# A change to a kernel

A Trainium2 kernel in raw Bass. Each change is traced through the code before it is run; then its result is given, and at the end why.

## The inputs

From the reference program:

~~~python
D_MODEL = 1024
BATCH = 1
SEQ = 256
DEPTH = 1
GLA_HEADS = 4
GLA_DK = D_MODEL // 8
GLA_DV = D_MODEL // 4
GLA_LOWRANK = 16
GLA_GATE_NORM = 16.0
GLA_CHUNK = 64
MOBA_HEADS = 8
MOBA_HD = D_MODEL // 8
MOBA_BLOCK = 256
MOBA_TOPK = 3
MOBA_Q_CHUNK = 16
ROPE_THETA = 500000.0
ROPE_DIM = MOBA_HD // 4
PEER_HEADS = 8
PEER_NKEYS = 128
PEER_N_EXPERTS = PEER_NKEYS * PEER_NKEYS
PEER_DKEY = 256
PEER_TOPK = 16
PEER_TOKEN_CHUNK = 128
DEEPNORM_ALPHA = (2.0 * DEPTH) ** 0.25
DEEPNORM_BETA = (8.0 * DEPTH) ** -0.25
LN_EPS = 1e-5
RMS_EPS = 1e-6
NEG_INF = -1e30
GLA_QK_W = GLA_HEADS * GLA_DK
GLA_V_W = GLA_HEADS * GLA_DV
MOBA_W = MOBA_HEADS * MOBA_HD
IN_SPLITS = (GLA_QK_W, GLA_QK_W, GLA_V_W, GLA_V_W, GLA_LOWRANK, MOBA_W, MOBA_W, MOBA_W, D_MODEL, D_MODEL)
IN_IS_VALUE = (False, False, True, False, False, False, False, True, False, False)
IN_WIDTH = sum(IN_SPLITS)
IN_SPLIT_POINTS = tuple(int(v) for v in np.cumsum(IN_SPLITS)[:-1])
def setup_inputs(seed: int = 0) -> dict:
    key = jax.random.key(seed)
    ks = jax.random.split(key, 16)
    f32 = jnp.float32
    def nrm(k, shape, s):
        return jax.random.normal(k, shape, f32) * s
    col_scale = jnp.concatenate([jnp.full((w,), DEEPNORM_BETA if is_v else 1.0, f32)
                                 for w, is_v in zip(IN_SPLITS, IN_IS_VALUE)])
    return {
        "x": nrm(ks[0], (BATCH, SEQ, D_MODEL), 1.0),
        "w_in": nrm(ks[1], (DEPTH, D_MODEL, IN_WIDTH), D_MODEL ** -0.5) * col_scale,
        "gla_w_decay": nrm(ks[2], (DEPTH, GLA_LOWRANK, GLA_QK_W), GLA_LOWRANK ** -0.5),
        "gla_b_decay": nrm(ks[3], (DEPTH, GLA_QK_W), 0.1),
        "gla_norm_g": 1.0 + nrm(ks[4], (DEPTH, GLA_DV), 0.02),
        "w_out": nrm(ks[5], (DEPTH, D_MODEL, D_MODEL), D_MODEL ** -0.5 * DEEPNORM_BETA),
        "ln1_g": 1.0 + nrm(ks[6], (DEPTH, D_MODEL), 0.02),
        "ln1_b": nrm(ks[7], (DEPTH, D_MODEL), 0.02),
        "peer_w_q": nrm(ks[8], (DEPTH, D_MODEL, PEER_HEADS * PEER_DKEY), D_MODEL ** -0.5),
        "peer_sub_keys": nrm(ks[9], (DEPTH, 2, PEER_NKEYS, PEER_DKEY // 2), (PEER_DKEY // 2) ** -0.5),
        "peer_u": nrm(ks[10], (DEPTH, PEER_N_EXPERTS, D_MODEL), D_MODEL ** -0.5),
        "peer_v": nrm(ks[11], (DEPTH, PEER_N_EXPERTS, D_MODEL), DEEPNORM_BETA),
        "ln2_g": 1.0 + nrm(ks[12], (DEPTH, D_MODEL), 0.02),
        "ln2_b": nrm(ks[13], (DEPTH, D_MODEL), 0.02),
    }
def setup_inputs(seed=0):
    import zlib
    import numpy as np
    out = dict(_drawn_inputs(seed))
    spreads = {}
    factors = {'gla_norm_g': 3.701, 'ln2_g': 2.89, 'ln2_b': 2.747}
    for name, (base, spread) in spreads.items():
        noise = np.random.default_rng([zlib.crc32(name.encode()), seed]).standard_normal(out[name].shape)
        drawn = base * np.exp(spread * noise) if base else spread * noise
        out[name] = __import__('jax').numpy.asarray(drawn.astype(out[name].dtype))
    for name, factor in factors.items():
        out[name] = (out[name] * factor).astype(out[name].dtype)
    return out
~~~

## The kernel

This version passes the check below. Parts that the changes do not touch are left out, as marked.

~~~python
import numpy as np
import concourse.bass as bass
from concourse import mybir
from concourse.alu_op_type import AluOpType as ALU
F32 = mybir.dt.float32
F32R = mybir.dt.float32r
BF16 = mybir.dt.bfloat16
U32 = mybir.dt.uint32
ACT = mybir.ActivationFunctionType
AX = mybir.AxisListType
P = 128
SEQ, D = 256, 1024
NT = SEQ // P
KC = D // P
W = 1024
NS = 4
AHEAD = NS - 1
GH, GDK, GDV, GLR, GC = 4, D // 8, D // 4, 16, 64
NCH = SEQ // GC
GATE_NORM = 16.0
MH, HD = 8, D // 8
# ... lines 22 to 27 left out
CW = 512
ORDER = (("q_b", 1024), ("k_b", 1024), ("v_b", 1024), ("q_a", 512), ("k_a", 512),
         ("v_a", 1024), ("r_a", 1024), ("gate_b", 1024), ("gate_a", 1024))
WIDTH_IN = (("q_a", 512), ("k_a", 512), ("v_a", 1024), ("r_a", 1024), ("lr", 16), ("q_b", 1024),
            ("k_b", 1024), ("v_b", 1024), ("gate_a", 1024), ("gate_b", 1024))
AT = {}
_o = 0
for _n, _w in ORDER:
    AT[_n] = _o
    _o += _w
PW = _o
NCHUNK = PW // CW
TILES_IN = NCHUNK * 4
TILES_OUT = D // P
# ... lines 42 to 44 left out
T_OUT = TILES_IN
T_Q = T_OUT + TILES_OUT
T_U = T_Q + TILES_Q
T_V = T_U + TILES_U
T_END = T_V + TILES_V
DVE_COLS = 3 * W // 4
LOOPED = 6
HEADS = 4 * LOOPED
HEAD_STEPS = dict(transposes=0, qk_copy=1, scores=2, maxima=3, exp=4, probs=5, probs_copy=6,
                  output=7, normalize=8)
GLA_TP, GLA_QK, GLA_WITHIN, GLA_COPIES = 47, (48, 49), 51, 52
# ... lines 56 to 67 stand in the diff
        self.first, self.i, self.per = first, i, per
        self.slot = first % NS
    def plus(self, n):
        return Tile(self.first + n, self.i, self.per)
    def number(self, add=0):
        return self.first + add if self.i is None else self.i * self.per + (self.first + add)
    def round(self, times=1, add=0):
        r = self.first // NS * times + add
        return r if self.i is None else self.i * (self.per // NS * times) + r
class Chain:
# ... lines 78 to 94 left out
    def do(self, ins):
        self.step(ins)
        self.wait()
# ... lines 98 to 100 left out
def hold(eng, sem, value, spare):
    eng.wait_ge(sem, value)
    eng.sem_inc(spare, 1)
def layer(nc, x, xT, w_lr, w_tiles_in, w_tiles_out, w_tiles_q, w_tiles_u, w_tiles_v, w_decay,
# ... lines 105 to 107 left out
    def place(name, shape, dt=F32, alias=None):
        size = int(np.prod(shape[1:])) * (2 if dt is BF16 else 4)
        offset = at[0] if alias is None else alias
        t = nc.alloc_sbuf_tensor_at(name, shape, dt, offset=offset)
        if alias is None:
            at[0] += (size + 31) // 32 * 32
        return t
    ring_at = at[0]
    raw = place("raw", [P, NS, W])
    wlo = place("wlo", [P, NS, W], F32R, alias=ring_at)
    whi = place("whi", [P, NS, W], F32R)
    act_at = at[0]
    ahi = place("ahi", [P, KC, SEQ], F32R)
    alo = place("alo", [P, KC, SEQ], F32R)
    hot_size = BLK * P * 4
    hot_i = [place(f"hot_i{b}", [P, BLK, P], alias=act_at + b * hot_size) for b in range(2)]
    hot_j = [place(f"hot_j{b}", [P, BLK, P], alias=act_at + (2 + b) * hot_size) for b in range(2)]
    xt = place("xt", [P, NT, D])
    ident = place("ident", [P, P])
    keys = place("keys", [P, 2, NK])
    iota = place("iota", [P, P])
# ... lines 129 to 134 stand in the diff
    xraw_at = at[0]
    xraw = place("xraw", [P, KC, SEQ])
    rope_t = place("rope_t", [P, 4, 2 * MH, HALF])
    state = place("state", [P, NCH - 1, GH, GDV], alias=xraw_at)
    g1b = place("g1b", [P, D])
    b1b = place("b1b", [P, D])
# ... lines 141 to 149 left out
    scan_mask = place("scan_mask", [P, SEQ])
# ... lines 151 to 153 left out
    wlr = place("wlr", [P, KC, GLR])
    lrT = place("lrT", [GLR, SEQ])
    wdec = place("wdec", [GLR, GH * GDK])
# ... lines 157 to 195 left out
    hhi = place("hhi", [P, NS, SEQ], F32R)
    hlo = place("hlo", [P, NS, SEQ], F32R)
    g2b = place("g2b", [P, D])
    b2b = place("b2b", [P, D])
    assert at[0] <= nc.sbuf_usable_end, at[0]
    ps = nc.alloc_psum_tensor("ps", [P, 8, CW], F32)
    HID = (2, 3, 4, 5)
    Y_BANKS = (4, 5, 2, 3)
    DS_BANKS = ((4, 5), (6, 7), (4, 5))
    OUTB = (6, 7, 0, 1)
    names = ("raw_full0 raw_full1 raw_full2 raw_full3 in_xT0 in_xT1 in_xT2 in_xT3 in_lr in_x in_small in_ln1 in_ln2 hi_ready "
# ... lines 207 to 214 stand in the diff
    class s:
        pass
    raw_full = [S[f"raw_full{n}"] for n in range(NS)]
    in_xT = [S[f"in_xT{n}"] for n in range(NS)]
    block = nc.Block()
    block.__enter__()
# ... lines 221 to 223 left out
    def _(sp):
        def load(tile, src, wait=True):
            if wait:
                sp.wait_ge(S["tiles_used"], tile.number(1 - NS))
            sp.dma_start(raw[:, tile.slot, :], src).then_inc(raw_full[tile.slot], 16)
        for k in range(NS):
            sp.dma_start(xraw[:, 2 * k:2 * k + 2, :], xT[:, 2 * k:2 * k + 2, :]).then_inc(in_xT[k], 16)
            load(Tile(k), w_tiles_in[k, :, :], wait=False)
        sp.dma_start(wlr[:, :, :], w_lr).then_inc(S["in_lr"], 16)
        for dst, src in ((wdec[:, :], w_decay), (bdec[:, :], b_decay), (rope_c[:, :, :], cos),
                         (rope_s[:, :, :], sin), (keys[:, :, :], keysT),
                         (gnorm[:, :], norm_g.to_broadcast([P, GDV]))):
            sp.dma_start(dst, src).then_inc(S["in_small"], 16)
        for first, n, src, skip in ((0, TILES_IN, w_tiles_in, 1), (T_OUT, TILES_OUT, w_tiles_out, 0),
                                    (T_Q, TILES_Q, w_tiles_q, 0), (T_U, TILES_U, w_tiles_u, 0),
                                    (T_V, TILES_V, w_tiles_v, 0)):
# ... lines 240 to 249 stand in the diff
    def _(pool):
        own = Chain(pool, S["pool_own"], S["spare"])
        def split_lo(tile):
            pool.wait_ge(S["hi_ready"], tile.number(1))
            pool.tensor_tensor(wlo[:, tile.slot, DVE_COLS:], raw[:, tile.slot, DVE_COLS:],
                               whi[:, tile.slot, DVE_COLS:].bitcast(F32), ALU.subtract)\
                .then_inc(S["lo_ready_pool"], 1)
        for m in range(AHEAD):
# ... lines 258 to 263 left out
        own.do(pool.iota(iota[:, :], [[1, P]], base=0, channel_multiplier=0,
                         allow_small_or_imprecise_dtypes=True))
        own.step(pool.memset(scan_mask[:, :].rearrange("p (c t) -> p c t", t=GC)[:, :, 0:1], 0.0))
        own.step(pool.affine_select(out=ident[:, :], in_=ident[:, :], compare_op=ALU.not_equal, fill=1.0,
                                    base=0, pattern=[[-1, P]], channel_multiplier=1))
# ... lines 269 to 272 left out
        own.do(pool.affine_select(out=chunk_mask[:, :], in_=chunk_mask[:, :], compare_op=ALU.is_ge,
                                  fill=0.0, base=0, pattern=[[1, P]], channel_multiplier=-1))
        own.do(pool.memset(chunk_mask[0:GC, GC:P], 0.0))
        pool.sem_inc(S["consts"], 1)
        for m in range(4):
            split_lo(Tile(m + AHEAD))
        pool.dma_start(xt[:, :, :], x.rearrange("(t p) d -> p t d", p=P)).then_inc(S["in_x"], 16)
        pool.dma_start(g1b[:, :], ln1_g.to_broadcast([P, D])).then_inc(S["in_ln1"], 16)
        pool.dma_start(b1b[:, :], ln1_b.to_broadcast([P, D])).then_inc(S["in_ln1"], 16)
        with pool.Fori(1, LOOPED - 2) as i:
            for k in range(4):
                split_lo(Tile(k, i, 4).plus(AHEAD))
        def rope():
            pool.wait_ge(S["in_small"], 96)
            for t in range(NT):
                pool.wait_ge(S[("evac_act", "evac_dve")[t]], 4)
                heads = proj[:, t, 0:2 * D].rearrange("p (h d) -> p h d", d=HD)
# ... lines 290 to 292 left out
                for n, (a, b) in enumerate(((x1, c), (x2, sn), (x1, sn), (x2, c))):
                    own.step(pool.tensor_tensor(rope_t[:, n, :, :], a, b, ALU.mult))
                    if n % 2:
                        yield
                own.wait()
                own.step(pool.tensor_tensor(x1, rope_t[:, 0, :, :], rope_t[:, 1, :, :], ALU.subtract))
                own.do(pool.tensor_tensor(x2, rope_t[:, 2, :, :], rope_t[:, 3, :, :], ALU.add))
                yield
        stretches = rope()
        for m in range(4 * (LOOPED - 2), 4 * LOOPED):
# ... lines 303 to 309 stand in the diff
                    pool.wait_ge(S["gates_f"], 1)
                    r = proj[:, t, AT["r_a"]:AT["r_a"] + D].rearrange("p (h v) -> p h v", v=GDV)
                    pool.tensor_tensor(r, r, gnorm[:, None, :].to_broadcast([P, GH, GDV]), ALU.mult)\
                        .then_inc(S["gates_p"], 1)
                if m == TIMES_GATE_B[t]:
                    pool.wait_ge(S["gates_f"], 2)
                    pool.wait_ge(S["mo_out"], MH)
# ... lines 317 to 325 stand in the diff
                split_lo(Tile(T_Q + k, i, NS).plus(AHEAD))
        def scale_j(n, b, i=None):
            if i is None:
                pool.wait_ge(S["hot_ready"], n + 1)
                if n >= HOTS:
                    pool.wait_ge(S["g_done"], n + 1 - HOTS)
# ... lines 332 to 336 left out
            pool.tensor_tensor(hot_j[b % HOTS][:, 0:POOL_TOKS, :],
                               raw_j[b % HOTS][:, :, 0:POOL_TOKS].rearrange("p j n -> p n j"),
                               g[:, :, None].to_broadcast([P, POOL_TOKS, P]), ALU.mult)\
                .then_inc(S["j_scaled"], 1)
        pool.wait_ge(S["selT_done"], 1)
        pool.wait_ge(S["tiles_used"], T_V)
        for n in range(GB):
            scale_j(n, n)
        with pool.Fori(1, SEQ // BLK // GB) as i:
            for b in range(GB):
                scale_j(None, b, i)
        pool.wait_ge(S["g_used"], SEQ // 8)
        pool.dma_start(g2b[:, :], ln2_g.to_broadcast([P, D])).then_inc(S["in_ln2"], 16)
        pool.dma_start(b2b[:, :], ln2_b.to_broadcast([P, D])).then_inc(S["in_ln2"], 16)
        with pool.Fori(0, TILES_V // NS - 1) as i:
# ... lines 352 to 357 stand in the diff
        def split_hi(tile):
            act.wait_ge(raw_full[tile.slot], tile.round(16, 16))
            act.activation(whi[:, tile.slot, :], raw[:, tile.slot, :], ACT.Copy)\
                .then_inc(S["hi_ready"], 1)
        def evac(c, bank, dst, reg):
            if reg:
                spare_hold(act, S["tiles_used"], c)
            else:
                act.wait_ge(S["tiles_used"], c)
            act.activation(dst, ps[:, bank, :], ACT.Copy).then_inc(S["evac_act"], 1)
        for k in range(NS):
            act.wait_ge(in_xT[k], 16)
            act.activation(ahi[:, 2 * k:2 * k + 2, :], xraw[:, 2 * k:2 * k + 2, :], ACT.Copy)\
                .then_inc(S["act_split_hi"], 1)
            if k < AHEAD:
                split_hi(Tile(k))
        for k in range(8):
# ... lines 375 to 382 stand in the diff
                split_hi(tile.plus(AHEAD))
                if k % 4 == 3:
                    evac(tile.number(1), 2 * (k // 4), proj[:, 0, bass.ds((i * 2 + k // 4) * CW, CW)], True)
        act.wait_ge(S["z_read"], 1)
        z, l = gla[0][:, :, :, :], gla[1][:, :, :, :]
        own.do(act.activation(l, z, ACT.Abs))
        own.do(act.activation(l, l, ACT.Exp, scale=-1.0))
        act.activation(l, l, ACT.Ln, bias=1.0).then_inc(S["gl_l"], 1)
# ... lines 391 to 396 stand in the diff
            if h is not None:
                act.wait_ge(S["mo_max"], h + 1)
                for t, (a, b) in enumerate(((0, P), (P, 3 * P))):
                    act.activation(probs[:, h % 2, a:b], masked[:, h % 2, a:b], ACT.Exp,
                                   bias=nmax[:, h % 2, t:t + 1], scale=scale,
                                   accum_out=rowsum[:, h % 4, t:t + 1]).then_inc(S["mo_exp"], 1)
            h = head_at("qk_copy", m)
            if h is not None:
                act.wait_ge(S["mo_tp"], h + 1)
                act.activation(qk[:, h % 2, :], ps[:, 4, :], ACT.Copy).then_inc(S["mo_qk"], 1)
            if m == SILU:
                act.wait_ge(S["evac_dve"], 12)
                act.wait_ge(S["evac_act"], 12)
                v = proj[:, :, AT["r_a"]:AT["r_a"] + D]
                own.do(act.activation(v, v, ACT.Silu))
                act.sem_inc(S["gates_f"], 1)
            if m == GLA_COPIES:
                act.wait_ge(S["gl_mm"], 1)
                for t in range(NT):
                    act.activation(ksT[:, t, :, :].rearrange("p h d -> p (h d)"), ps[:, 4 + t, :], ACT.Copy)\
                        .then_inc(S["gl_ks"], 1)
            if m == GATE_B:
                act.wait_ge(S["evac_dve"], 14)
                act.wait_ge(S["evac_act"], 14)
                v = proj[:, :, AT["gate_b"]:AT["gate_b"] + D]
                own.do(act.activation(v, v, ACT.Sigmoid))
                act.sem_inc(S["gates_f"], 1)
            for t in range(NT):
                if m == GLA_SSQ[t]:
                    act.wait_ge(S["gl_o"], t + 1)
                    for h in range(GH):
                        own.do(act.activation(square[:, :], gla_banks(t, h), ACT.Square,
                                              accum_out=ssq[:, t * GH + h:t * GH + h + 1]))
                    act.sem_inc(S["gl_ssq"], 1)
                if m == GLA_SQRT[t]:
                    act.wait_ge(S["gl_var"], t + 1)
                    act.activation(rrms[:, t * GH:(t + 1) * GH], ssq[:, t * GH:(t + 1) * GH], ACT.Sqrt)\
                        .then_inc(S["gl_sqrt"], 1)
            if m == GATE_A:
# ... lines 436 to 441 stand in the diff
            if q == 3 and c == LOOPED + 1:
                act.wait_ge(S["gl_sum"], 1)
                own.do(act.activation(gla[1][:, :, :, :], gla[0][:, :, :, :], ACT.Exp,
                                      scale=-1.0 / GATE_NORM))
                own.step(act.activation(gla[0][:, :, :, :], gla[0][:, :, :, :], ACT.Exp,
                                        scale=1.0 / GATE_NORM))
            if q == 3 and c == LOOPED + 2:
                act.activation(gla[3][:, :, :, :], gla[2][:, :, :, :], ACT.Exp, scale=1.0 / GATE_NORM)
# ... lines 450 to 472 stand in the diff
                act.activation(ahi[:, 4 * j:4 * j + 4, t * P:(t + 1) * P],
                               ps[:, 2 + 2 * t + j, :].rearrange("p (k n) -> p k n", n=P), ACT.Copy)\
                    .then_inc(S["act_split_hi"], 1)
        with act.Fori(0, TILES_Q // 4) as i:
            for k in range(4):
                tile = Tile(T_Q + k, i, 4)
                split_hi(tile.plus(AHEAD))
                act.wait_ge(S["tiles_used"], tile.number(1))
                act.activation(qs[:, k % 2, :], ps[:, HID[k], 0:SEQ], ACT.Copy).then_inc(S["q_copied"], 1)
        with act.Fori(0, NT * PH - 1) as i:
            for k in range(8):
                tile = Tile(T_U + k, i, 8)
                if k > 0:
                    split_hi(tile.plus(AHEAD))
                spare_hold(act, S["tiles_used"], tile.number(1))
                act.activation(H[:, bass.ds(i * 8 + k, 1), :].rearrange("p a n -> p (a n)"),
                               ps[:, HID[k % 4], 0:SEQ], ACT.Gelu).then_inc(S["hid_used"], 1)
                if k == 0:
                    split_hi(tile.plus(AHEAD))
        for m in range(T_V - 8, T_V):
            split_hi(Tile(m + AHEAD))
            act.wait_ge(S["tiles_used"], m + 1)
            act.activation(H[:, m - T_U, :], ps[:, HID[m % 4], 0:SEQ], ACT.Gelu).then_inc(S["hid_used"], 1)
            if m == T_V - 4:
                act.wait_ge(S["r_neg"], 1)
                act.activation(gdiff[:, :], gdiff[:, :], ACT.Exp).then_inc(S["r_exp"], 1)
        def scale_hots(n, b, i=None):
# ... lines 500 to 508 left out
            act.activation(gate8[:, b % HOTS, 0:BLK - POOL_TOKS], g, ACT.Copy).then_inc(S["act_own"], 1)
            act.activation(hot_i[b % HOTS][:, :, :], raw_i[b % HOTS][:, :, :].rearrange("p i n -> p n i"), ACT.Copy)
            act.wait_ge(S["act_own"], own.n + n + 1 if i is None else i * GB + (own.n + b + 1))
            for k in range(POOL_TOKS, BLK):
                last = act.activation(hot_j[b % HOTS][:, k, :], raw_j[b % HOTS][:, :, k], ACT.Copy,
                                      scale=gate8[:, b % HOTS, k - POOL_TOKS:k - POOL_TOKS + 1])
            last.then_inc(S["hots_wide"], 1)
        act.wait_ge(S["selT_done"], 1)
        act.wait_ge(S["tiles_used"], T_V)
        for n in range(GB):
            scale_hots(n, n)
        with act.Fori(1, SEQ // BLK // GB) as i:
            for b in range(GB):
                scale_hots(None, b, i)
        def split_h(tile):
            n = tile.number(-T_V)
            if tile.i is None:
                if tile.first - T_V >= NS:
                    act.wait_ge(S["tiles_used"], tile.number(1 - NS))
            else:
                spare_hold(act, S["tiles_used"], tile.number(1 - NS))
            src = H[:, n, :] if tile.i is None else H[:, bass.ds(n, 1), :].rearrange("p a n -> p (a n)")
            act.activation(hhi[:, tile.slot, :], src, ACT.Copy).then_inc(S["w_hi"], 1)
        act.wait_ge(S["g_used"], SEQ // 8)
        for k in range(AHEAD):
            split_h(Tile(T_V + k))
        for k in range(4):
            split_h(Tile(T_V + k + AHEAD))
            split_hi(Tile(T_V + k + AHEAD))
        with act.Fori(1, TILES_V // 4 - 1) as i:
            for k in range(4):
                tile = Tile(T_V + k, i, 4).plus(AHEAD)
                split_h(tile)
                split_hi(tile)
        for m in range(T_END - 4 + AHEAD, T_END):
            split_h(Tile(m))
# ... lines 545 to 552 stand in the diff
        def split_lo(tile):
            dve.wait_ge(S["hi_ready"], tile.number(1))
            dve.tensor_tensor(wlo[:, tile.slot, 0:DVE_COLS], raw[:, tile.slot, 0:DVE_COLS],
                              whi[:, tile.slot, 0:DVE_COLS].bitcast(F32), ALU.subtract)\
                .then_inc(S["lo_ready_dve"], 1)
        for k in range(NS):
            dve.wait_ge(S["act_split_hi"], k + 1)
            dve.tensor_tensor(alo[:, 2 * k:2 * k + 2, :], xraw[:, 2 * k:2 * k + 2, :],
                              ahi[:, 2 * k:2 * k + 2, :].bitcast(F32), ALU.subtract)\
                .then_inc(S["act_split_lo"], 1)
            if k < AHEAD:
                split_lo(Tile(k))
        for k in range(8):
            split_lo(Tile(k + AHEAD))
            if k % 4 == 3:
                dve.wait_ge(S["tiles_used"], k + 1)
                dve.tensor_copy(proj[:, 1, k // 4 * CW:(k // 4 + 1) * CW], ps[:, 2 * (k // 4) + 1, :])\
# ... lines 570 to 572 left out
        for h in range(GH):
            own.step(dve.tensor_scalar(gla[0][:, h, :, :].rearrange("p c t -> p (c t)"),
                                       ps[:, 4 + h // 2, (h % 2) * SEQ:(h % 2 + 1) * SEQ],
                                       bdec[:, h:h + 1], None, ALU.add))
        own.wait()
        dve.sem_inc(S["z_read"], 1)
        with dve.Fori(1, LOOPED // 2) as i:
# ... lines 580 to 583 left out
                    spare_hold(dve, S["tiles_used"], tile.number(1))
                    dve.tensor_copy(proj[:, 1, bass.ds((i * 2 + k // 4) * CW, CW)],
                                    ps[:, 2 * (k // 4) + 1, :]).then_inc(S["evac_dve"], 1)
        def decay_sums():
# ... lines 588 to 609 left out
            dve.sem_inc(S["gl_sum"], 1)
        scale = HD ** -0.5
# ... lines 612 to 623 left out
        def y(t, half):
            z = proj[:, t, AT["r_a"] + half * CW:AT["r_a"] + (half + 1) * CW]
            yb = proj[:, t, half * CW:(half + 1) * CW]
            own.do(dve.tensor_tensor(z, z, proj[:, t, AT["gate_a"] + half * CW:AT["gate_a"] + (half + 1) * CW],
                                     ALU.mult))
            dve.tensor_tensor(yb, yb, z, ALU.add).then_inc(S["y_ready"], 1)
        for m in range(4 * LOOPED, T_OUT):
# ... lines 631 to 665 left out
            if m == GLA_STATE[0]:
                dve.wait_ge(S["gl_ds"], 1)
                own.do(dve.tensor_copy(state[:, 0, :, :].rearrange("p (b h) v -> p b (h v)", b=2), ps[:, 4:6, :]))
                dve.sem_inc(S["gl_state"], 1)
            for n in range(1, NCH - 1):
                if m == GLA_STATE[n]:
# ... lines 672 to 679 left out
                    dve.sem_inc(S["gl_state"], 1)
            for t in range(NT):
                four = slice(t * GH, (t + 1) * GH)
                if m == GLA_VAR[t]:
                    dve.wait_ge(S["gl_ssq"], t + 1)
                    dve.tensor_scalar(ssq[:, four], ssq[:, four], 1.0 / GDV, RMS_EPS, ALU.mult, ALU.add)\
                        .then_inc(S["gl_var"], 1)
                if m == GLA_RMS[t]:
                    dve.wait_ge(S["gl_sqrt"], t + 1)
                    own.do(dve.reciprocal(rrms[:, four], rrms[:, four]))
                    dve.wait_ge(S["gates_p"], t + 1)
                    for h in range(GH):
                        f = proj[:, t, AT["r_a"] + h * GDV:AT["r_a"] + (h + 1) * GDV]
                        own.step(dve.scalar_tensor_tensor(out=f, in0=gla_banks(t, h),
                                                          scalar=rrms[:, t * GH + h:t * GH + h + 1], in1=f,
                                                          op0=ALU.mult, op1=ALU.mult))
                    own.wait()
            if m == Y_HALF:
                dve.wait_ge(S["gates_p"], 2 * NT)
                dve.wait_ge(S["gate_a_ready"], 1)
                for t in range(NT):
                    y(t, 0)
            split_lo(Tile(m + AHEAD))
            if c == LOOPED + 1 or c == LOOPED and q == 3:
                next(sums, None)
            if q == 3 and c < NCHUNK - 2:
# ... lines 706 to 721 stand in the diff
                    xs = xt[:, t, half * CW:(half + 1) * CW]
                    own.step(dve.scalar_tensor_tensor(out=xs, in0=xs, scalar=ALPHA, in1=ps[:, banks[2 * t + half], :],
                                                      op0=ALU.mult, op1=ALU.add))
                own.wait()
                for half in range(2):
                    own.step(dve.bn_stats(stats[:, t, half, :], xt[:, t, half * CW:(half + 1) * CW]))
                own.wait()
                own.do(dve.bn_aggr(mv[:, t, :], stats[:, t, :, :].rearrange("p a b -> p (a b)")))
                dve.tensor_scalar(rstd[:, t:t + 1], mv[:, t, 1:2], LN_EPS, None, ALU.add)\
                    .then_inc(S["ln_var"], 1)
            def apply(t):
                dve.wait_ge(S["ln_sqrt"], NT * n + t + 1)
                own.do(dve.reciprocal(rstd[:, t:t + 1], rstd[:, t:t + 1]))
                halves = [slice(half * CW, (half + 1) * CW) for half in range(2)]
                for cols in halves:
                    own.step(dve.scalar_tensor_tensor(out=xt[:, t, cols], in0=xt[:, t, cols], scalar=mv[:, t, 0:1],
                                                      in1=g[:, cols], op0=ALU.subtract, op1=ALU.mult))
                own.wait()
                for cols in halves:
                    dve.scalar_tensor_tensor(out=xt[:, t, cols], in0=xt[:, t, cols], scalar=rstd[:, t:t + 1],
# ... lines 742 to 760 stand in the diff
                split_lo(tile.plus(AHEAD))
                spare_hold(dve, S["sc_done"], i * 4 + (k + 1))
                dst = H[:, SC:NK, :].rearrange("p (t h) n -> p t (h n)", t=NT)
                dve.tensor_copy(dst[:, :, bass.ds(i * (4 * NK) + k * NK, NK)],
                                ps[:, k % 2, 0:2 * NK].rearrange("p (t k) -> p t k", t=NT))\
                    .then_inc(S["sc_copied"], 1)
        def routing(i):
            dve_max, dve_idx = dve.max, dve.max_index
            own.do(dve.tensor_copy(s_cur[:, :, :].rearrange("p a k -> p (a k)"),
                                   H[:, bass.ds(i + SC, 1), :].rearrange("p a n -> p (a n)")))
            for a in range(2):
                own.do(dve_max(top[:, a, 0:8], s_cur[:, a, :]))
                own.step(dve_idx(topi[:, a, 0:8], top[:, a, 0:8], s_cur[:, a, :]))
                own.do(dve.match_replace(s_cut[:, a, :], top[:, a, 0:8], s_cur[:, a, :], LOWEST))
                yield
                own.do(dve_max(top[:, a, 8:16], s_cut[:, a, :]))
                own.do(dve_idx(topi[:, a, 8:16], top[:, a, 8:16], s_cut[:, a, :]))
            yield
            own.step(dve.tensor_copy(topf[:, :, :], topi[:, :, :]))
            own.do(dve.tensor_tensor(cand[:, :, :], top[:, 0, :, None].to_broadcast([P, TOPK, TOPK]),
                                     top[:, 1, None, :].to_broadcast([P, TOPK, TOPK]), ALU.add))
            c1, c2 = (x[:, :, :].rearrange("p a b -> p (a b)") for x in (cand, cand_cut))
            own.do(dve_max(best[:, 0:8], c1))
            own.step(dve_idx(pos[:, 0:8], best[:, 0:8], c1))
            own.do(dve.match_replace(c2, best[:, 0:8], c1, LOWEST))
# ... lines 786 to 833 left out
        def into_h(n, b, i=None):
# ... lines 835 to 841 left out
            dve.tensor_tensor(hv, hv, g, ALU.mult).then_inc(S["g_used"], 1)
        steps = routing(NT * PH - 1)
        for k in range(8):
# ... lines 845 to 848 left out
            if k == 3:
# ... lines 850 to 853 left out
                dve.sem_inc(S["r_neg"], 1)
            if k == 4:
                dve.wait_ge(S["r_exp"], 1)
# ... lines 857 to 860 left out
                dve.sem_inc(S["sel_done"], 1)
            if k == 6:
# ... lines 863 to 865 left out
                dve.sem_inc(S["selT_done"], 1)
# ... lines 867 to 870 left out
        dve.wait_ge(S["hid_used"], TILES_U)
# ... lines 872 to 879 left out
        def split_h(tile):
# ... lines 881 to 884 left out
            else:
                dve.wait_ge(S["w_hi"], tile.number(1 - T_V))
# ... lines 887 to 891 left out
        for k in range(4):
            split_h(Tile(T_V + k + AHEAD))
            split_lo(Tile(T_V + k + AHEAD))
        with dve.Fori(1, TILES_V // 4 - 1) as i:
            for k in range(4):
                tile = Tile(T_V + k, i, 4).plus(AHEAD)
                split_h(tile)
                split_lo(tile)
        for m in range(T_END - 4 + AHEAD, T_END):
            split_h(Tile(m))
            split_lo(Tile(m))
        dve.wait_ge(S["in_ln2"], 32)
        layer_norm((0, 1, 2, 3), 1, g2b[:, :], b2b[:, :], T_END, "out_ready")
    @block.tensor
    def _(pe):
        def tile_ready(tile):
            pe.wait_ge(S["lo_ready_dve"], tile.number(1))
            pe.wait_ge(S["lo_ready_pool"], tile.number(1))
# ... lines 910 to 913 left out
        def project(tile, c2, q):
            tile_ready(tile)
            for t in range(NT):
                for kk in range(2):
                    k = 2 * q + kk
                    cols = slice(kk * CW, (kk + 1) * CW)
# ... lines 920 to 934 stand in the diff
            last = pe.matmul(ps[:, 4 + h // 2, (h % 2) * SEQ:(h % 2 + 1) * SEQ],
                             wdec[:, h * GDK:(h + 1) * GDK], lrT[:, :], start=True, stop=True)
        last.then_inc(S["z_done"], 1)
        with pe.Fori(1, LOOPED // 2) as i:
            for c in range(2):
                pe.wait_ge(S["evac_act"], i * 2 + (c - 1))
                pe.wait_ge(S["evac_dve"], i * 2 + (c - 1))
                for q in range(4):
                    project(Tile(4 * c + q, i, 8), c, q)
        def turn(dst, src):
            return pe.transpose(dst, src, ident[:, :])
        def head_transposes(h):
# ... lines 947 to 949 left out
            for n, part in enumerate((0, D)):
                for t in range(NT):
                    last = turn(ps[:, 4, (2 * n + t) * P:(2 * n + t + 1) * P],
                                proj[:, t, part + h * HD:part + (h + 1) * HD])
# ... lines 954 to 1000 left out
        def gla_increment(c):
# ... lines 1002 to 1005 left out
            else:
                pe.wait_ge(S["gl_state"], 1)
# ... lines 1008 to 1013 left out
        def gla_output(t):
            pe.wait_ge(S["gl_state"], t + 2)
            for h in range(GH):
                v = AT["v_a"] + h * GDV
                bank = ((6, 7), (4, 5))[t][h // 2]
                cols = slice((h % 2) * GDV, (h % 2 + 1) * GDV)
                last = pe.matmul(ps[:, bank, cols], attT[:, t, h, :], proj[:, t, v:v + GDV], start=True,
                                 stop=False, skip_group_check=True)
                for c in (2 * t, 2 * t + 1):
                    if c > 0:
                        rows = slice((c % 2) * GC, (c % 2 + 1) * GC)
                        last = pe.matmul(ps[rows, bank, cols], flat(3, h)[:, c * GC:(c + 1) * GC],
                                         state[:, c - 1, h, :], start=False, stop=True, skip_group_check=True)
            last.then_inc(S["gl_o"], 1)
        for m in range(4 * LOOPED, T_OUT):
# ... lines 1029 to 1032 left out
            project(Tile(m), c % 2, q)
# ... lines 1034 to 1039 left out
                gla_transposes()
            if m == GLA_WITHIN:
                gla_within()
            for n in range(NCH - 1):
                if m == GLA_DS[n]:
                    gla_increment(n)
# ... lines 1046 to 1052 stand in the diff
                    for t in range(NT):
                        k = 2 * b + kk
# ... lines 1055 to 1060 stand in the diff
                last = three(ps[:, OUTB[2 * t + half], :], ahi[:, k, t * P:(t + 1) * P], alo[:, k, t * P:(t + 1) * P],
# ... lines 1062 to 1067 stand in the diff
            out_half(tile, k, 0)
            out_half(tile, k, 1).then_inc(S["tiles_used"], 1)
        pe.wait_ge(S["act_split_lo"], NS + 4)
        for t in range(NT):
            for k in range(TILES_OUT - TAIL, TILES_OUT):
                tile = Tile(T_OUT + k)
                tile_ready(tile)
                last = out_half(tile, k, t)
                if t == 1:
                    last.then_inc(S["tiles_used"], 1)
            if t == 0:
# ... lines 1079 to 1085 stand in the diff
        pe.wait_ge(S["act_split_lo"], NS + 8)
        def by_tokens(tile, bank):
            tile_ready(tile)
            for k in range(KC):
                cols = slice(k * P, (k + 1) * P)
                o = ps[:, bank, 0:SEQ]
                wh, wl = whi[:, tile.slot, cols], wlo[:, tile.slot, cols]
                last = three(o, wh, wl, ahi[:, k, :], alo[:, k, :], k == 0, k == KC - 1)
            last.then_inc(S["tiles_used"], 1)
        def scores(k, i=None):
            if i is None:
                pe.wait_ge(S["q_copied"], k + 1)
                if k >= 2:
                    pe.wait_ge(S["sc_copied"], k - 1)
            else:
                pe.wait_ge(S["q_copied"], i * 4 + (k + 1))
                pe.wait_ge(S["sc_copied"], i * 4 + (k - 1))
# ... lines 1103 to 1105 left out
            last.then_inc(S["sc_done"], 1)
        by_tokens(Tile(T_Q), HID[0])
        for k in range(4):
            by_tokens(Tile(T_Q + k + 1), HID[(k + 1) % 4])
# ... lines 1110 to 1116 left out
        with pe.Fori(1, TILES_U // 4 - 1) as i:
            for k in range(4):
                pe.wait_ge(S["hid_used"], i * 4 + (k - 3))
                by_tokens(Tile(T_U + k, i, 4), HID[k])
        for m in range(T_V - 4, T_V):
# ... lines 1122 to 1128 left out
            pe.wait_ge(S["hid_used"], m - T_U - 3)
# ... lines 1130 to 1143 left out
        pe.wait_ge(S["hid_used"], TILES_U)
# ... lines 1145 to 1149 left out
        def values(tile, t, start, stop):
            tok = slice(t * P, (t + 1) * P)
            for half in range(2):
                cols = slice(half * CW, (half + 1) * CW)
# ... lines 1154 to 1160 left out
        def values_ready(tile):
            pe.wait_ge(S["w_lo"], tile.number(1 - T_V))
            tile_ready(tile)
        for k in range(4):
            values_ready(Tile(T_V + k))
            values(Tile(T_V + k), 0, k == 0, False)
            values(Tile(T_V + k), 1, k == 0, False).then_inc(S["tiles_used"], 1)
        with pe.Fori(1, TILES_V // 4 - 1) as i:
            for k in range(4):
# ... lines 1170 to 1172 left out
                values(tile, 1, False, False).then_inc(S["tiles_used"], 1)
        for m in range(T_END - 4, T_END - TAIL):
            values_ready(Tile(m))
            values(Tile(m), 0, False, False)
            values(Tile(m), 1, False, False).then_inc(S["tiles_used"], 1)
        for t in range(NT):
            for m in range(T_END - TAIL, T_END):
                values_ready(Tile(m))
                last = values(Tile(m), t, False, m == T_END - 1)
                if t == 1:
                    last.then_inc(S["tiles_used"], 1)
# ... lines 1184 to 1230 left out
~~~

## The check

Each version is built for the chip and then run in the instruction-level simulator with its race detector on. The run must end, and the outputs must be finite and agree with the reference within bounds. A version can fail by a data race, a semaphore race, a deadlock, NaN or inf, wrong values, a read of memory that it has not written, or a refusal by the build. The simulator fills memory that was never written with NaN and refuses most reads of bytes that still belong to an earlier tile.

## Change 1, to the kernel above

~~~diff
--- before.py
+++ after.py
@@ -56,12 +56,13 @@
 SILU, TIMES_NORM = 49, (51, 52)
 GLA_DS, GLA_STATE, GLA_OUT, GLA_SSQ, GLA_VAR = (53, 54, 55), (54, 55, 56), (56, 57), (57, 58), (58, 59)
 GLA_SQRT, GLA_RMS = (59, 60), (60, 61)
-GATE_B, TIMES_GATE_B, GATE_A, Y_HALF = 56, (58, 59), 60, 62
+GATE_B, TIMES_GATE_B, GATE_A, Y_HALF = 56, (57, 58), 60, 61
 TAIL = 3
 BLK = 8
 HOTS = 2
 GB = 4
 POOL_TOKS = 6
+Y_LATE = 2
 LAG = 3
 class Tile:
     def __init__(self, first, i=None, per=0):
@@ -129,6 +130,7 @@
     stats = place("stats", [P, NT, 2, 6])
     mv = place("mv", [P, NT, 2])
     rstd = place("rstd", [P, NT])
+    shift = place("shift", [P, 1])
     gate_warm = place("gate_warm", [P, 1])
     work_at = at[0]
     proj = place("proj", [P, NT, PW])
@@ -207,8 +209,8 @@
              "lo_ready_dve lo_ready_pool tiles_used evac_act evac_dve consts act_split_hi "
              "act_split_lo lr_done lr_copied z_done z_read roped mo_tp mo_qk mo_s mo_max mo_exp "
              "mo_pt mo_ptc mo_o mo_out gl_l gl_sum gl_exp gl_tp gl_qk gl_mm gl_ks gl_att gl_ds "
-             "gl_state gl_o gl_ssq gl_var gl_sqrt gates_f gates_p gate_a_ready y_ready y_tp out_done ln_var "
-             "ln_sqrt ln_half ln_pool ln_done x1_tp q_copied sc_done sc_copied hid_used r_neg r_exp "
+             "gl_state gl_o gl_ssq gl_var gl_sqrt gates_f gates_p gate_a_ready y_ready y_tp out_done ln_var ln_shift ln_scaled ln_times_g "
+             "ln_sqrt ln_half ln_pool ln_done x1_tp ln_done0 out_ready0 q_copied sc_done sc_copied hid_used r_neg r_exp "
              "half_done sel_done sel_tp selT_done iota8_ready hot_ready j_scaled hots_wide g_done g_used w_hi w_lo v_done out_ready "
              "stored dve_own pool_own act_own spare ").split()
     S = {n: nc.alloc_semaphore(n) for n in names}
@@ -240,10 +242,10 @@
             with sp.Fori(skip, n // NS) as i:
                 for k in range(NS):
                     load(Tile(first + k, i, NS), src[bass.ds(i * NS + k, 1), :, :].rearrange("a p n -> p (a n)"))
-        for t in range(NT):
+        for t, ready in enumerate(("out_ready0", "out_ready")):
             for half in range(2):
                 cols = slice(half * CW, (half + 1) * CW)
-                sp.wait_ge(S["out_ready"], 2 * t + half + 1)
+                sp.wait_ge(S[ready], half + 1)
                 sp.dma_start(out[t * P:(t + 1) * P, cols], xt[:, t, cols]).then_inc(S["stored"], 16)
         sp.wait_ge(S["stored"], 32 * NT)
     @block.gpsimd
@@ -303,7 +305,11 @@
             split_lo(Tile(m + AHEAD))
             next(stretches, None)
         pool.sem_inc(S["roped"], 1)
-        for m in range(4 * LOOPED, T_Q):
+        def ln_bias(b, done):
+            for half in range(2):
+                cols = slice(half * CW, (half + 1) * CW)
+                pool.tensor_tensor(xt[:, 0, cols], xt[:, 0, cols], b[:, cols], ALU.add).then_inc(S[done], 1)
+        for m in range(4 * LOOPED, T_Q - AHEAD):
             split_lo(Tile(m + AHEAD))
             for t in range(NT):
                 if m == TIMES_NORM[t]:
@@ -317,9 +323,18 @@
                     yb = proj[:, t, 0:D]
                     pool.tensor_tensor(yb, yb, proj[:, t, AT["gate_b"]:AT["gate_b"] + D], ALU.mult)\
                         .then_inc(S["gates_p"], 1)
+        for k in range(AHEAD):
+            tile = Tile(T_Q + k)
+            pool.wait_ge(S["hi_ready"], tile.number(1))
+            pool.tensor_tensor(wlo[:, tile.slot, :], raw[:, tile.slot, :], whi[:, tile.slot, :].bitcast(F32),
+                               ALU.subtract).then_inc(S["lo_ready_pool"], 1)
+            if k == 0:
+                pool.wait_ge(S["in_ln1"], 32)
+                pool.wait_ge(S["ln_times_g"], 1)
+                ln_bias(b1b, "ln_done0")
         for m in range(T_Q, T_Q + 4):
             split_lo(Tile(m + AHEAD))
-        pool.wait_ge(S["ln_done"], 2 * NT)
+        pool.wait_ge(S["ln_done"], 2)
         pool.tensor_copy(iota8[:, :, :], iota[:, :, None].to_broadcast([P, P, BLK])).then_inc(S["iota8_ready"], 1)
         with pool.Fori(1, (T_V - T_Q) // NS) as i:
             for k in range(NS):
@@ -352,6 +367,10 @@
             for k in range(NS):
                 split_lo(Tile(T_V + k, i, NS).plus(AHEAD))
         split_lo(Tile(T_END - 1))
+        pool.wait_ge(S["in_ln2"], 32)
+        pool.wait_ge(S["ln_scaled"], 2)
+        own.do(pool.tensor_tensor(xt[:, 0, :], xt[:, 0, :], g2b[:, :], ALU.mult))
+        ln_bias(b2b, "out_ready0")
     @block.scalar
     def _(act):
         own = Chain(act, S["act_own"], S["spare"])
@@ -375,8 +394,9 @@
             split_hi(Tile(k + AHEAD))
             if k % 4 == 3:
                 evac(k + 1, 2 * (k // 4), proj[:, 0, k // 4 * CW:(k // 4 + 1) * CW], False)
-        act.wait_ge(S["lr_done"], 1)
-        act.activation(lrT[:, :], ps[0:GLR, 4, 0:SEQ], ACT.Copy).then_inc(S["lr_copied"], 1)
+            if k == 4:
+                act.wait_ge(S["lr_done"], 1)
+                act.activation(lrT[:, :], ps[0:GLR, 4, 0:SEQ], ACT.Copy).then_inc(S["lr_copied"], 1)
         with act.Fori(1, LOOPED // 2) as i:
             for k in range(8):
                 tile = Tile(k, i, 8)
@@ -391,6 +411,11 @@
         scale = HD ** -0.5
         def gla_banks(t, h):
             return ps[:, ((6, 7), (4, 5))[t][h // 2], (h % 2) * GDV:(h % 2 + 1) * GDV]
+        def gate_a_rest():
+            act.wait_ge(S["tiles_used"], T_OUT)
+            for t in range(NT):
+                act.activation(proj[:, t, AT["gate_a"] + CW:AT["gate_a"] + D], ps[:, 2 + t, :], ACT.Sigmoid)\
+                    .then_inc(S["gate_a_ready"], 1)
         for m in range(4 * LOOPED, T_OUT):
             c, q = divmod(m, 4)
             h = head_at("exp", m)
@@ -436,6 +461,8 @@
                 act.wait_ge(S["tiles_used"], T_OUT - 4)
                 act.activation(proj[:, :, AT["gate_a"]:AT["gate_a"] + CW], ps[:, 0:2, :], ACT.Sigmoid)\
                     .then_inc(S["gate_a_ready"], 1)
+            if m == T_OUT - 1:
+                gate_a_rest()
             split_hi(Tile(m + AHEAD))
             if q == 3 and c < NCHUNK - 2:
                 evac(m + 1, 2 * (c % 2), proj[:, 0, c * CW:(c + 1) * CW], False)
@@ -450,23 +477,30 @@
                 act.activation(gla[4][:, :, :, :], gla[4][:, :, :, :], ACT.Exp, scale=1.0 / GATE_NORM)
                 act.activation(elast[:, :, :, None], gla[2][:, :, :, GC - 1:GC], ACT.Exp,
                                scale=1.0 / GATE_NORM).then_inc(S["gl_exp"], 1)
-        act.wait_ge(S["tiles_used"], T_OUT)
-        for t in range(NT):
-            act.activation(proj[:, t, AT["gate_a"] + CW:AT["gate_a"] + D], ps[:, 2 + t, :], ACT.Sigmoid)\
-                .then_inc(S["gate_a_ready"], 1)
-        for b in range(4):
+        def ln_sqrt(n, t):
+            act.wait_ge(S["ln_var"], NT * n + t + 1)
+            act.activation(rstd[:, t:t + 1], rstd[:, t:t + 1], ACT.Sqrt).then_inc(S["ln_sqrt"], 1)
+        def layer_norm(n, t):
+            ln_sqrt(n, t)
+            act.wait_ge(S["ln_shift"], n + 1)
+            act.activation(xt[:, t, :], xt[:, t, :], ACT.Identity, bias=shift[:, :], scale=rstd[:, t:t + 1])\
+                .then_inc(S["ln_scaled"], 1)
+        def y_high(b):
             act.wait_ge(S["y_tp"], b + 1)
             act.activation(ahi[:, 2 * b:2 * b + 2, :].rearrange("p k n -> p (k n)"), ps[:, Y_BANKS[b], :],
                            ACT.Copy).then_inc(S["act_split_hi"], 1)
+        y_high(0)
+        y_high(1)
         for k in range(TILES_OUT):
             split_hi(Tile(T_OUT + k + AHEAD))
-            if k == 0:
+            if k == Y_LATE - 1:
+                y_high(2)
+                y_high(3)
                 own.do(act.activation(gate_warm[:, :], ident[:, 0:1], ACT.Sqrt))
-        def ln_sqrt(n, t):
-            act.wait_ge(S["ln_var"], NT * n + t + 1)
-            act.activation(rstd[:, t:t + 1], rstd[:, t:t + 1], ACT.Sqrt).then_inc(S["ln_sqrt"], 1)
-        for t in range(NT):
-            ln_sqrt(0, t)
+            if k == TILES_OUT - 2:
+                layer_norm(0, 0)
+            if k == TILES_OUT - 1:
+                ln_sqrt(0, 1)
         for t in range(NT):
             for j in range(2):
                 act.wait_ge(S["x1_tp"], 2 * t + j + 1)
@@ -545,8 +579,8 @@
             split_hi(Tile(m))
         own.n += SEQ // BLK
         own.do(act.activation(gate_warm[:, :], ident[:, 0:1], ACT.Sqrt))
-        for t in range(NT):
-            ln_sqrt(1, t)
+        layer_norm(1, 0)
+        ln_sqrt(1, 1)
     @block.vector
     def _(dve):
         own = Chain(dve, S["dve_own"], S["spare"])
@@ -706,16 +740,21 @@
                 dve.wait_ge(S["tiles_used"], m + 1)
                 dve.tensor_copy(proj[:, 1, c * CW:(c + 1) * CW], ps[:, 2 * (c % 2) + 1, :])\
                     .then_inc(S["evac_dve"], 1)
-        for t in range(NT):
-            dve.wait_ge(S["gate_a_ready"], t + 2)
-            y(t, 1)
-        for b in range(4):
+        def y_low(b):
             dve.wait_ge(S["act_split_hi"], NS + b + 1)
             dve.tensor_tensor(alo[:, 2 * b:2 * b + 2, :].rearrange("p k n -> p (k n)"), ps[:, Y_BANKS[b], :],
                               ahi[:, 2 * b:2 * b + 2, :].rearrange("p k n -> p (k n)").bitcast(F32),
                               ALU.subtract).then_inc(S["act_split_lo"], 1)
-        for k in range(TILES_OUT):
+        y_low(0)
+        for t in range(NT):
+            dve.wait_ge(S["gate_a_ready"], t + 2)
+            y(t, 1)
+        y_low(1)
+        for k in range(TILES_OUT - AHEAD):
             split_lo(Tile(T_OUT + k + AHEAD))
+            if k == Y_LATE - 1:
+                y_low(2)
+                y_low(3)
         def layer_norm(banks, n, g, b, tiles, done):
             def total(t):
                 for half in range(2):
@@ -742,19 +781,30 @@
                                              in1=b[:, cols], op0=ALU.mult, op1=ALU.add).then_inc(S[done], 1)
             dve.wait_ge(S["half_done"], n + 1)
             total(0)
-            apply(0)
+            dve.wait_ge(S["ln_sqrt"], NT * n + 1)
+            own.do(dve.reciprocal(rstd[:, 0:1], rstd[:, 0:1]))
+            dve.scalar_tensor_tensor(out=shift[:, :], in0=mv[:, 0, 0:1], scalar=-1.0, in1=rstd[:, 0:1],
+                                     op0=ALU.mult, op1=ALU.mult).then_inc(S["ln_shift"], 1)
+            if n == 0:
+                dve.wait_ge(S["ln_scaled"], 1)
+                dve.tensor_tensor(xt[:, 0, :], xt[:, 0, :], g, ALU.mult).then_inc(S["ln_times_g"], 1)
             dve.wait_ge(S["tiles_used"], tiles)
+            if n == 0:
+                dve.sem_inc(S["lo_ready_dve"], AHEAD)
             total(1)
+            if n == 0:
+                x1_low(0)
             apply(1)
-        dve.wait_ge(S["in_x"], 16)
-        dve.wait_ge(S["in_ln1"], 32)
-        layer_norm(OUTB, 0, g1b[:, :], b1b[:, :], T_Q, "ln_done")
-        for t in range(NT):
+        def x1_low(t):
             for j in range(2):
                 dve.wait_ge(S["act_split_hi"], NS + 4 + 2 * t + j + 1)
                 part = (slice(None), slice(4 * j, 4 * j + 4), slice(t * P, (t + 1) * P))
                 dve.tensor_tensor(alo[part], ps[:, 2 + 2 * t + j, :].rearrange("p (k n) -> p k n", n=P),
                                   ahi[part].bitcast(F32), ALU.subtract).then_inc(S["act_split_lo"], 1)
+        dve.wait_ge(S["in_x"], 16)
+        dve.wait_ge(S["in_ln1"], 32)
+        layer_norm(OUTB, 0, g1b[:, :], b1b[:, :], T_Q, "ln_done")
+        x1_low(1)
         with dve.Fori(0, TILES_Q // 4) as i:
             for k in range(4):
                 tile = Tile(T_Q + k, i, 4)
@@ -920,15 +970,15 @@
                     last = three(ps[:, 2 * c2 + t, :], ahi[:, k, t * P:(t + 1) * P], alo[:, k, t * P:(t + 1) * P],
                                  whi[:, tile.slot, cols], wlo[:, tile.slot, cols], k == 0, k == KC - 1)
             last.then_inc(S["tiles_used"], 1)
-        for c in range(2):
-            for q in range(4):
-                if c == 0:
-                    pe.wait_ge(S["act_split_lo"], q + 1)
-                project(Tile(4 * c + q), c, q)
+        for q in range(4):
+            pe.wait_ge(S["act_split_lo"], q + 1)
+            project(Tile(q), 0, q)
         pe.wait_ge(S["in_lr"], 16)
         for c in range(KC):
             last = pe.matmul(ps[0:GLR, 4, 0:SEQ], wlr[:, c, :], xraw[:, c, :], start=c == 0, stop=c == KC - 1)
         last.then_inc(S["lr_done"], 1)
+        for q in range(4):
+            project(Tile(4 + q), 1, q)
         pe.wait_ge(S["in_small"], 96)
         pe.wait_ge(S["lr_copied"], 1)
         for h in range(GH):
@@ -1046,7 +1096,7 @@
             for t in range(NT):
                 if m == GLA_OUT[t]:
                     gla_output(t)
-        for half in range(2):
+        def turn_y(half):
             pe.wait_ge(S["y_ready"], NT * (half + 1))
             for b in (2 * half, 2 * half + 1):
                 for kk in range(2):
@@ -1055,6 +1105,7 @@
                         last = turn(ps[:, Y_BANKS[b], (kk * NT + t) * P:(kk * NT + t + 1) * P],
                                     proj[:, t, k * P:(k + 1) * P])
                 last.then_inc(S["y_tp"], 1)
+        turn_y(0)
         def out_half(tile, k, t):
             for half in range(2):
                 cols = slice(half * CW, (half + 1) * CW)
@@ -1062,6 +1113,8 @@
                              whi[:, tile.slot, cols], wlo[:, tile.slot, cols], k == 0, k == KC - 1)
             return last
         for k in range(TILES_OUT - TAIL):
+            if k == Y_LATE:
+                turn_y(1)
             pe.wait_ge(S["act_split_lo"], NS + k // 2 + 1)
             tile = Tile(T_OUT + k)
             tile_ready(tile)
@@ -1079,7 +1132,7 @@
                 last.then_inc(S["half_done"], 1)
         for t in range(NT):
             for j in range(2):
-                pe.wait_ge(S["ln_done"], 2 * t + j + 1)
+                pe.wait_ge(S[("ln_done0", "ln_done")[t]], j + 1)
                 for k in range(4):
                     last = turn(ps[:, 2 + 2 * t + j, k * P:(k + 1) * P], xt[:, t, (4 * j + k) * P:(4 * j + k + 1) * P])
                 last.then_inc(S["x1_tp"], 1)
~~~

### Trace

1. Hunks in order:
   - Constants: TIMES_GATE_B (57,58), Y_HALF 61, Y_LATE 2.
   - `shift` [P,1], 32 bytes.
   - Semaphores ln_shift, ln_scaled, ln_times_g, ln_done0, out_ready0.
   - SP output waits, split by t.
   - Pool: `ln_bias`, loop end T_Q-AHEAD, three full-width lo splits, and `ln_done` wait 2.
   - Pool tail: g2b product and b2b sum.
   - Act: lr copy moved to k == 4.
   - Act: `gate_a_rest` at m == T_OUT-1; y_high split around out tiles; layer_norm/ln_sqrt inside the TILES_OUT loop; second norm likewise.
   - DVE: y_low split, loop of 5, new norm for t=0, `sem_inc(lo_ready_dve, AHEAD)`, x1_low.
   - PE: lr matmul between chunks 0 and 1, turn_y(0)/turn_y(1), ln_done0 waits.

2. Numbers. PW = 8192, NCHUNK = 16, T_OUT = 64, TILES_OUT = 8, T_Q = 72. Slot = tile % 4. `raw` and `wlo` share bytes, so a slot is reloaded only after `tiles_used` ≥ tile-3.

3. lr move. Act at k=4 runs `split_hi(Tile(7))`, whose load waits tiles_used ≥ 4, then waits lr_done. PE raises lr_done after tiles 0..3 and in_lr, needing nothing beyond those tiles. Bank 4 is apart from banks 0..3 used by chunks 0 and 1. The z matmuls still wait `lr_copied`. Closed.

4. Earlier gates. Pool at m=57 runs split_lo(60), then waits gates_f 2. That comes from act at m=56, which needs evac counts of 14, raised at m=55. Could mo_out hold it? The head schedule function is left out. A head's normalize does not depend on pool's tile-60 split unless it runs later than tile 60, while GLA_TP=47 follows the heads' use of bank 4. DVE at m=61 runs the RMS block for t=1 (`own.wait()`), then waits gates_p 4 and gate_a_ready 1. Act gives gate_a_ready at m=60 on tiles_used 60. PE reaches that with lo splits from DVE m ≤ 56. No cycle.

5. `gate_a_rest` precedes split_hi(66). It waits tiles_used 64. PE tile 63 needs hi(63), done at act m=60, and lo(63), done at DVE m=60. DVE at m=63 waits for hi 67 meanwhile, which blocks only itself. Closed.

6. y pipeline. PE turn_y(0) needs y_ready 2 and writes banks 4,5. These held GLA output t=1, read by DVE before y(t,0). Act y_high(0) writes ahi[0:2] after tiles_used 64, so no projection still reads it. DVE y_low(0) waits act_split_hi 5. PE tile 64 waits act_split_lo 5. Does `out_half` overwrite banks 0,1 before act reads gate_a's first half there? y_ready 2 follows gate_a_ready 1, so they are read. Banks 6,7 held GLA t=0, read at DVE m=60.

7. Second half. PE runs tiles 64 and 65 (both wait 5), then turn_y(1), which waits y_ready 4. DVE delivers that from gate_a_ready 2 and 3. Banks 2,3 were read by gate_a_rest before those. Act k=1 runs split_hi(68), needing tiles_used 65, so PE tile 64 must finish. It does with act_split_lo 5, and DVE gave y_low(0) before anything that waits on it. Act then waits y_tp 3 and 4. DVE after split_lo(68) waits act_split_hi 7 and 8. PE tile 66 waits 6, tile 68 waits 7, the tail waits 8. Every wait has an earlier supplier.

8. Lo tiles 72..74. DVE covers k=0..4, tiles 67..71. Pool's main loop ends at m=68, tile 71, then writes all 1024 columns of 72, 73, 74. PE's tile_ready for 72 needs lo_ready_dve 73 and lo_ready_pool 73. The DVE `sem_inc` of 3 brings 72 to 75. Can it satisfy a wait early? It comes after tiles_used 72, when all waits up to 72 are met. The data itself is guarded by lo_ready_pool. DVE's next split is tile 75, raising 76, matching number(1). No gap.

9. Norm 0, deadlock question. Act k=6 runs split_hi(73), whose load needs tiles_used 70, i.e. PE's t=1 pass over tile 69. PE needs lo up to 71, done before DVE enters the norm. Act then waits ln_var 1 (total(0), after half_done), takes the square root, and waits ln_shift 1. DVE waits ln_sqrt 1, forms the reciprocal (`own.do`), then shift, raising ln_shift. Act scales xt[:,0] and raises ln_scaled; DVE multiplies by g; pool waits ln_times_g 1 and adds b1b. Pool's preceding work is tile 72 lo, needing hi_ready 73 from act k=5. No cycle.

10. Continuation. DVE waits tiles_used 72 and runs total(1), raising ln_var 2. Act k=7 runs split_hi(74), then ln_sqrt(0,1), then x1 copies. DVE `x1_low(0)` before apply(1) waits act_split_hi 9 and 10. Those need x1_tp from PE, which needs ln_done0 from pool, and none need apply(1). Apply(1) waits ln_sqrt 2, already raised before act's copies. PE t=1 waits ln_done 1 and 2, and only apply(1) now raises ln_done, twice. Pool's wait of 2 matches. `x1_low` is defined before layer_norm is called.

11. Memory in that stretch. PE writes banks 2,3 for t=0 after act_split_lo 8, so y_low is finished there. DVE total(1) reads banks 0,1. ahi/alo tokens 0..127 are rewritten after PE's tile 71 matmuls, ordered by x1_tp. rstd[:,0] is written by sqrt, then by the reciprocal, and is read by act after ln_shift. rstd[:,1] is other bytes. Shift is first read after ln_shift.

12. iota8 write after ln_done 2: its place is left out. If it shares proj or g1b/b1b, apply(1) is done, the t=0 g product came earlier on DVE, and pool's own b1b reads were confirmed: PE waited ln_done0, then x1_tp, act, DVE x1_low(0), and apply(1) raised ln_done. This chain orders them even across the Q7 cores.

13. Norm 1. Act waits ln_var 3 and raises ln_sqrt 3; DVE waits NT+1 = 3, raising ln_shift 2; act raises ln_scaled 2. Pool waits in_ln2 32 and ln_scaled 2, multiplies, waits its own chain, and adds, raising out_ready0 twice. SP waits 1 and 2 there, then out_ready 1 and 2 from apply(1). Rewriting xt[:,0] in total(0) follows PE's transposes through act_split_hi. Is pool's `own.n` still right after the Fori loops? Part of `scale_j` is left out; its printed tensor op raises j_scaled, not pool_own, and the printed split_lo ops raise lo_ready_pool.

14. Legality. Pool touches only SBUF. `ACT.Identity` takes [P,1] bias and scale; the Trainium skill's "ScalarE: Activation LUTs" page allows such pointer operands, and identity is in every set. The arithmetic x·rstd − mean·rstd equals the old form within fp32 rounding. Growth is 32 bytes, and the total cannot be formed.

15. The riskiest access is PE reading the DVE columns of `wlo` for tiles 72..74, closed by `.then_inc(S["lo_ready_pool"], 1)` on the full-width subtract. The next riskiest is x1_low(0) before apply(1), closed by ln_done0 coming from pool. No fault is found; what remains is in the left-out lines. The forecast is a pass.

Verdict before the run: it passes the check (chance of passing: 85 in 100).

### Result

The version passed the check.

## Why change 1 passed

A near version failed with a semaphore race:

~~~text
SemaphoreRace: DVE (I-1928) increments semaphore 114:lo_ready_dve from 72 to 75 and is not ordered after PE (I-3749)'s wait for it >= 70, which can be met by DVE (I-1923) (incremented it to 70) and also by this update: on hardware the wait may pass after either.
~~~

From that version to this one:

~~~diff
--- before.py
+++ after.py
@@ -756,5 +756,4 @@
                 y_low(2)
                 y_low(3)
-        dve.sem_inc(S["lo_ready_dve"], AHEAD)
         def layer_norm(banks, n, g, b, tiles, done):
             def total(t):
@@ -791,4 +790,6 @@
                 dve.tensor_tensor(xt[:, 0, :], xt[:, 0, :], g, ALU.mult).then_inc(S["ln_times_g"], 1)
             dve.wait_ge(S["tiles_used"], tiles)
+            if n == 0:
+                dve.sem_inc(S["lo_ready_dve"], AHEAD)
             total(1)
             if n == 0:
~~~

The most fragile point is the counter `lo_ready_dve`. Pool now does the full-width lo splits of tiles 72, 73 and 74, so DVE fills its own count with `dve.sem_inc(S["lo_ready_dve"], AHEAD)`, from 72 to 75, with no subtract behind it. That bare increment must not meet a wait meant for real data.

`dve.wait_ge(S["tiles_used"], tiles)` with `tiles` = T_Q = 72 keeps it right. PE raises `tiles_used` to 72 only after its t = 1 pass over tile 71, so every `tile_ready` wait up to 72 has passed. The waits for 73 to 75 are also tied to data by `lo_ready_pool`, which Pool's full-width subtracts raise.

The near version put the same increment right after the `y_low`/`split_lo` loop. The message names it: I-1928, 72 to 75, unordered after PE's wait for >= 70, the wait for tile 69. I-1923 makes the 70. The PSUM page states the mechanism: a sequencer instruction waits only for prior dispatch, not completion. The addition of three could then reach 70 while DVE's subtracts were still in flight, and PE could read `wlo` too early; on a chip this is not run. The deciding rule, that one wait must not be reachable by a different unordered increment, comes from the message.

The trace in hindsight. The forecast was right. Step 8 decided it: the increment of three "comes after tiles_used 72, when all waits up to 72 are met", and the data of tiles 72 to 74 is guarded by `lo_ready_pool`. The result settles for the simulator the doubts over `mo_out` in step 4, the place of `iota8` in step 12 and `own.n` in step 13; all three rested on left-out lines. Step 15 named the PE reads of `wlo` for tiles 72 to 74 as riskiest. The near run shows the earlier waits, such as >= 70, were the fragile ones, and step 8 had covered them.

To carry over. When work moves to another engine and the old engine tops up its counter with a bare `sem_inc`, check that the bare increment is ordered after every earlier wait on that counter, or after the increments that the wait counts, and that the new engine's counter covers the data.
